# A change to a kernel

A Trainium2 kernel in Tile for eight cores. Each change is traced through the code before it is run; then its result is given, and at the end why.

## The inputs

From the reference program:

~~~python
D_MODEL = 2048
BATCH = 1
SEQ = 256
DEPTH = 1
GRID_W = 64
CTX_LEN = 256
EPS = 1e-6
POOL_GROUPS = 4
POOL_WINDOWS = (2, 4, 8, 16)
POOL_W = D_MODEL // 2
POOL_GC = POOL_W // POOL_GROUPS
POOL_OUT = D_MODEL // POOL_GROUPS
FOUR_GROUPS = 4
FOUR_W = D_MODEL // 2
FOUR_GC = FOUR_W // FOUR_GROUPS
D_SSD = D_MODEL
HEAD_DIM = 64
SSD_HEADS = D_SSD // HEAD_DIM
SSD_GROUPS = 4
HEADS_PER_GROUP = SSD_HEADS // SSD_GROUPS
D_STATE = 128
CONV_W = 5
CHUNK = 128
D_FF = ((8 * D_MODEL // 3 + 255) // 256) * 256
XBC = D_SSD + 2 * SSD_GROUPS * D_STATE
SSD_IN = XBC + 2 * SSD_HEADS
Z_OFF = SSD_IN
POOL_OFF = Z_OFF + D_SSD
FOUR_OFF = POOL_OFF + POOL_W
GATE_OFF = FOUR_OFF + FOUR_W
N_IN = GATE_OFF + 3 * D_MODEL
kernel_name = "hybrid_pool_fourier_ssd_prefix_dit"
_drawn_inputs = setup_float32
def setup_float32(seed: int = 0) -> dict:
    key = jax.random.key(0)
    ks = jax.random.split(key, 26)
    f32 = jnp.float32
    nrm = lambda k, shape, s: jax.random.normal(k, shape, f32) * s
    dt0 = jnp.exp(jax.random.uniform(ks[12], (DEPTH, 2, SSD_HEADS), f32, math.log(1e-3), math.log(1e-1)))
    return {
        "x": nrm(ks[0], (BATCH, SEQ, D_MODEL), 1.0),
        "c": nrm(ks[1], (BATCH, D_MODEL), 1.0),
        "ctx": nrm(ks[2], (BATCH, CTX_LEN, D_MODEL), 1.0),
        "c_ctx": nrm(ks[3], (D_MODEL,), 1.0),
        "w_ada": nrm(ks[4], (DEPTH, D_MODEL, 6 * D_MODEL), 0.5 * D_MODEL ** -0.5),
        "b_ada": nrm(ks[5], (DEPTH, 6 * D_MODEL), 0.01),
        "norm_mix_w": 1.0 + nrm(ks[6], (DEPTH, D_MODEL), 0.05),
        "norm_ffn_w": 1.0 + nrm(ks[7], (DEPTH, D_MODEL), 0.05),
        "w_in": nrm(ks[8], (DEPTH, D_MODEL, N_IN), D_MODEL ** -0.5),
        "conv_w": nrm(ks[9], (DEPTH, CONV_W, XBC), CONV_W ** -0.5),
        "conv_b": nrm(ks[10], (DEPTH, XBC), 0.01),
        "a_log": jnp.log(jax.random.uniform(ks[11], (DEPTH, 2, SSD_HEADS), f32, 1.0, 16.0)),
        "dt_bias": dt0 + jnp.log(-jnp.expm1(-dt0)),
        "d_skip": 1.0 + nrm(ks[13], (DEPTH, SSD_HEADS), 0.1),
        "ssd_norm_w": 1.0 + nrm(ks[14], (DEPTH, D_SSD), 0.05),
        "w_ssd_out": nrm(ks[15], (DEPTH, D_SSD, D_MODEL), D_SSD ** -0.5),
        "w_pool": nrm(ks[16], (DEPTH, POOL_GROUPS, POOL_GC, POOL_OUT), POOL_GC ** -0.5),
        "pool_scale": 1.0 + nrm(ks[17], (DEPTH, D_MODEL), 0.05),
        "w_fourier": nrm(ks[18], (DEPTH, FOUR_W, D_MODEL), FOUR_W ** -0.5),
        "w_out": nrm(ks[19], (DEPTH, D_MODEL, D_MODEL), D_MODEL ** -0.5),
        "w_ffn_gate": nrm(ks[20], (DEPTH, D_MODEL, D_FF), D_MODEL ** -0.5),
        "w_ffn_up": nrm(ks[21], (DEPTH, D_MODEL, D_FF), D_MODEL ** -0.5),
        "w_ffn_down": nrm(ks[22], (DEPTH, D_FF, D_MODEL), D_FF ** -0.5),
        "final_norm_w": 1.0 + nrm(ks[23], (D_MODEL,), 0.05),
    }
def setup_float32(seed=0):
    import zlib
    import numpy as np
    out = dict(_drawn_inputs(seed))
    spreads = {}
    factors = {'ctx': 5.477,
     'c_ctx': 5.234,
     'b_ada': 4.558,
     'norm_mix_w': 3.438,
     'norm_ffn_w': 3.723,
     'conv_b': 59.61,
     'd_skip': 200.0,
     'ssd_norm_w': 23.834,
     'pool_scale': 6.794}
    for name, (base, spread) in spreads.items():
        noise = np.random.default_rng([zlib.crc32(name.encode()), seed]).standard_normal(out[name].shape)
        drawn = base * np.exp(spread * noise) if base else spread * noise
        out[name] = __import__('jax').numpy.asarray(drawn.astype(out[name].dtype))
    for name, factor in factors.items():
        out[name] = (out[name] * factor).astype(out[name].dtype)
    return out
def setup_inputs():
    return {k: jnp.asarray(v).astype(jnp.bfloat16) for k, v in setup_float32(0).items()}
~~~

## The kernel

This version passes the check below. Parts that the changes do not touch are left out, as marked.

~~~python
import numpy as np
import ml_dtypes
from concourse import mybir
import concourse.bass as bass
BF = mybir.dt.bfloat16
F32 = mybir.dt.float32
ACT = mybir.ActivationFunctionType
ALU = mybir.AluOpType
ET = mybir.EngineType
RG = [list(range(8))]
EPS = 1e-6
CORE = ("core_a", "core_b", "hbm")
def input_shard_spec():
    return {
        "w_ssd_out": (None, None, CORE),
        "w_fourier": (None, None, CORE),
        "w_out": (None, None, CORE),
        "w_ffn_gate": (None, None, CORE),
        "w_ffn_up": (None, None, CORE),
        "w_ffn_down": (None, CORE, None),
    }
def _box(n, w):
    i = np.arange(n)
    lo = np.clip(i - w // 2, 0, n)
    hi = np.clip(i + (w - w // 2), 0, n)
    m = np.zeros((n, n))
    for r in range(n):
        m[r, lo[r]:hi[r]] = 1.0 / (hi[r] - lo[r])
    return m
def _constants():
    b16 = ml_dtypes.bfloat16
    t = np.arange(128)
    U = (t[:, None] <= t[None, :]).astype(np.float32)
    L = (t[:, None] >= t[None, :]).astype(np.float32)
    tri = np.concatenate([U, np.ones((128, 128), np.float32), L], axis=1).astype(b16)
    a = 2 * np.pi * np.outer(np.arange(256), np.arange(256)) / 256
    C, S = np.cos(a) / 16, np.sin(a) / 16
# ... lines 38 to 48 left out
    selc = np.zeros((128, 8), np.float32)
# ... lines 50 to 52 left out
    return tri, np.eye(128).astype(b16), kc, cc, selc.astype(b16)
def bc(ap, axis, shape):
    return ap.unsqueeze(axis).to_broadcast(shape)
def kernel(tc, ins, outs):
    nc = tc.nc
    PE, V, A, G = nc.tensor, nc.vector, nc.scalar, nc.gpsimd
    out = outs[0]
    tri_c, id_c, kc_c, cc_c, selc_c = [nc.inline_tensor(c, name=n) for c, n in zip(_constants(), ("k_tri", "k_id", "k_kc", "k_cc", "k_selc"))]
    pid = nc.sync.partition_id()
    pidA = nc.scalar.partition_id()
    grp = pid // 2
    grpP = nc.tensor.partition_id() // 2
    loads = []
    held = []
    sizes = []
    def after(later, earlier, why):
        tc.add_manual_dep(later.ins, earlier.ins.name, mybir.DependencyInfo(mybir.DependencyClass.Sync, mybir.DependencyReason.DATA), reason=why)
    def load(o, i):
        ins_ = nc.sync.dma_start(out=o, in_=i)
        size = int(np.prod(o.shape)) * 2
        sizes.append(size)
        total = 0
        for n in range(len(loads) - 1, -1, -1):
            total += sizes[n]
            if total + size > 1700000:
                after(ins_, loads[n], "few loads in flight")
                break
        while held:
            after(ins_, held.pop(), "exchange first")
        loads.append(ins_)
        return ins_
    with tc.tile_pool(name="big", bufs=1) as big, tc.tile_pool(name="sm", bufs=1) as sm, \
            tc.tile_pool(name="ps", bufs=8, space=bass.MemoryType.PSUM) as pp, \
            tc.manual_schedule(engines={ET.PE, ET.SP, ET.DVE, ET.Activation, ET.Pool}):
        def B(name, shape, off, dt=BF):
            return big.tile(shape, dt, name=name, offset=off)
        def T(name, shape, dt=BF, tag=None):
            return sm.tile(shape, dt, name=name, tag=tag or name)
        def PS(name, shape, dt=F32):
            return pp.tile(shape, dt, name=name, tag="bank")
        def mm(o, l, r, start=False, stop=False):
            return PE.matmul(o, l, r, start=start, stop=stop, skip_group_check=True)
# ... lines 95 to 97 left out
        adaS = [32768, 40960, 49152, 73728]
        wssd = B("wssd", [128, 16, 256], 81920)
        wfour = B("wfour", [128, 8, 256], 90112)
        wpool = B("wpool", [128, 2, 256], 94208)
        wout = B("wout", [128, 16, 256], 99328)
# ... lines 103 to 110 left out
        rowsN = T("rowsN", [2, 128])
        V.memset(rows[:], 0.0)
        cv = T("cv", [128, 2, 16])
        nc.scalar.dma_start(out=cv[:, 0, :], in_=ins["c"][0].rearrange("(p k) -> p k", p=128))
        nc.scalar.dma_start(out=cv[:, 1, :], in_=ins["c_ctx"].rearrange("(p k) -> p k", p=128))
        ident = T("ident", [128, 128])
        nc.scalar.dma_start(out=ident[:], in_=id_c[:])
        ones_c = T("ones_c", [128, 1])
        V.memset(ones_c[:], 1.0)
        warm = T("warm", [128, 1])
        A.activation(warm[:], ones_c[:], ACT.Silu)
        bada = ins["b_ada"][0].rearrange("(c n) -> c n", c=6)
        nc.scalar.dma_start(out=rowsA[:], in_=bada[:, bass.ds(pidA * 256, 256)])
        nc.scalar.dma_start(out=rowsN[:], in_=ins["norm_mix_w"][0][bass.ds(pidA * 256, 256)].rearrange("(j p) -> j p", p=128))
        small = []
        def ld(out, in_):
            small.append((out, in_))
        def rowld(r0, vec, off, n):
            ld(rows[r0:r0 + n, :], vec[bass.ds(off, n * 128)].rearrange("(j p) -> j p", p=128))
        brow = T("brow", [1, 288])
        V.memset(brow[0:1, 16:32], 0.0)
        cbrow = T("cbrow", [1, 384])
        for ct in range(4):
# ... lines 134 to 143 left out
        rows2 = T("rows2", [6, 128])
# ... lines 145 to 147 left out
        selc = T("selc", [128, 8])
# ... lines 149 to 152 left out
        cc_ = T("cc", [128, 2, 512], tag="cc")
        def load2(o, i, n=2):
            load(o, i)
            for _ in range(n):
                if small:
                    a, b = small.pop(0)
                    nc.sync.dma_start(out=a, in_=b)
        kp = lambda ap: ap.rearrange("(k p) n -> p k n", p=128)
        pk = lambda ap: ap.rearrange("(p k) n -> p k n", p=128)
        win = kp(ins["w_in"][0])
        wada = pk(ins["w_ada"][0])
        for tt in range(2):
# ... lines 165 to 169 left out
        ones_r = T("ones_r", [1, 128])
# ... lines 171 to 175 left out
        e8 = T("e8", [128, 8], F32)
        G.memset(e8[:], float(np.e))
        class Exchange:
            def __init__(self, *dsts):
                self.cm = tc.collective(replica_groups=RG, shared_outs=list(dsts), sems=len(dsts))
                self.cc = self.cm.__enter__()
                self.n = 0
                self.open = []
            def send(self, dst, src, pattern="R p f -> S p R f", how="repeat"):
                sem = self.cc.sems[self.n]
                self.n += 1
                self.open.append((sem, self.cc.remote_dma_broadcast_einops(dst, src, remote_sem=sem, **{how: pattern}), dst))
            def wait(self, n=1):
                for _ in range(n):
                    sem, inc, dst = self.open.pop(0)
                    self.cc.wait_inc(sem, inc, acquire=[dst])
            def close(self):
                self.cm.__exit__(None, None, None)
        def hilo(dst, src):
            V.tensor_copy(dst[:, 0:2], src)
            return V.tensor_tensor(dst[:, 2:4], src, dst[:, 0:2], ALU.subtract)
        adag = T("adag", [128, 8, 8], F32)
        xa = Exchange(xg[0][:], adag[:], xg[1][:], cg[:])
        cs = T("cs", [128, 16, 2])
# ... lines 200 to 222 left out
        bada_col = lambda ch: colsA[:, 0:12].rearrange("p (j c) -> p c j", c=6)[:, ch, :]
# ... lines 224 to 251 left out
        hT = B("hT", [128, 16, 512], 140288)
        def modulate(c0, v, src, ks, plan):
            for k in ks:
                o, a, b = hT[:, k, c0:c0 + 256].rearrange("p (r t) -> p r t", r=8), adat(k, v), adat(k, v + 1)
                e = plan[k % len(plan)]
                if e == "A":
                    A.activation(o, src(k), ACT.Identity, scale=a, bias=b)
                else:
                    {"V": V, "G": G}[e].tensor_scalar(o, src(k), a, b, ALU.mult, ALU.add)
        xsrc = lambda k: xg[k // 8][:, :, (k % 8) * 32:(k % 8) * 32 + 32]
        csrc = lambda k: cg[:, :, k * 32:k * 32 + 32]
        xa.wait(2)
        modulate(0, 0, xsrc, range(8), "VAVG")
        xa.send(cg[:], cs_[:])
        xa.wait(1)
        modulate(0, 0, xsrc, range(8, 16), "VAVG")
        xa.wait(1)
        xa.close()
        uT = T("uT", [128, 4, 260])
        uTc = T("uTc", [128, 3, 260])
# ... lines 272 to 274 left out
        def proj(uo, c0, cts):
            n = len(cts)
            p_ = PS("pj", [128, 2, 256])
            for k in range(16):
                for i, ct in enumerate(cts):
                    mm(p_[:, i, :], w1[:, k, ct * 128:(ct + 1) * 128], hT[:, k, c0:c0 + 256], start=(i == 0 and k == 0), stop=(k == 15))
            A.copy(uo[:, cts[0], 2:258], p_[:, 0, :])
            if n == 2:
                V.tensor_copy(uo[:, cts[1], 2:258], p_[:, 1, :])
        dtp = PS("dtp", [128, 4, 8])
        def dtproj(tts):
            for tt in tts:
                for k in range(16):
                    mm(dtp[:, tt, :], hT[:, k, tt * 128:(tt + 1) * 128], wdt[:, k, :, 0:4], start=(tt == 0 and k == 0), stop=(k == 15))
        colp = PS("colp", [128, 48], BF)
        PE.transpose(colp[:], rows[:], ident[0:48, 0:48])
        cols = T("cols", [128, 48], F32)
        V.tensor_copy(cols[:], colp[:])
        diag = T("diag", [128, 15, 128], tag="dg")
        def mkdiag(a, b):
            for i in range(a, b):
                V.tensor_scalar(diag[:, i, :], ident[:], cols[:, 16 + i:17 + i], None, ALU.mult)
        mkdiag(0, 10)
        proj(uT, 0, [0, 1])
        def conv_t(uo, dst):
            p_ = PS("cvp", [128, 2, 256])
            for tt in range(2):
                mm(p_[:, tt, :], ones_r[:], cbrow[0:1, 0:256], start=(tt == 0))
            for tt in range(2):
                for ct in range(2):
                    for tap in range(5):
                        mm(p_[:, tt, ct * 128:(ct + 1) * 128], uo[:, ct, tap + tt * 128:tap + tt * 128 + 128], diag[:, 5 * ct + tap, :], stop=(ct == 1 and tap == 4))
            A.activation(dst[:], p_[:], ACT.Silu)
        xs = T("xs", [128, 2, 256], tag="xs")
        xc = T("xc", [128, 2, 256], tag="xc")
        conv_t(uT, xs)
        modulate(256, 2, csrc, range(16), "VAVG")
        proj(uTc, 256, [0, 1])
        dtproj((0, 1, 2, 3))
        proj(uT, 0, [2])
        wgs = []
        ada2 = []
        def load_wg(i):
            wgs.append(B("wg%d" % i, [128, 16, 256], 57344 + 8192 * i))
            for h in range(2):
                load(wgs[i][:, 8 * h:8 * h + 8, :], win[:, 8 * h:8 * h + 8, bass.ds(pid * 256 + 7232 + 2048 * i, 256)])
        def load_ada2(i):
            t_ = B("ada2_%d" % i, [128, 16, 256], adaS[i])
            ada2.append(t_)
            for h in range(2):
                load(t_[:, 8 * h:8 * h + 8, :], wada[:, 8 * h:8 * h + 8, bass.ds((3, 4, 2, 5)[i] * 2048 + pid * 256, 256)])
        load_wg(0)
        load_wg(1)
        load_ada2(0)
        load_ada2(1)
        load_wg(2)
        load(wpool[:], ins["w_pool"][0][bass.ds(grp, 1), :, bass.ds((pid % 2) * 256, 256)].rearrange("o (c p) e -> p (o c) e", p=128))
        load(wfour[:], kp(ins["w_fourier"][0]))
        for h in range(2):
            load(wssd[:, 8 * h:8 * h + 8, :], kp(ins["w_ssd_out"][0])[:, 8 * h:8 * h + 8, :])
        load_ada2(2)
        for h in range(2):
            load(wout[:, 8 * h:8 * h + 8, :], kp(ins["w_out"][0])[:, 8 * h:8 * h + 8, :])
        xown = T("xown", [128, 2, 256])
        load(xown[:], ins["x"][0].rearrange("(a p) d -> p a d", p=128)[:, :, bass.ds(pid * 256, 256)])
        bcp = PS("bcp", [128, 288])
        mm(bcp[:], ones_r[:], brow[:], start=True, stop=True)
        brd = T("brd", [128, 288], F32)
        V.tensor_copy(brd[:, 0:20], bcp[:, 0:20])
        A.copy(brd[:, 32:288], bcp[:, 32:288])
        nega = T("nega", [128, 8], F32)
        G.tensor_tensor(nega[:], e8[:], brd[:, 8:16], ALU.pow)
        sel = B("sel", [128, 8, 128], 123904)
        G.tensor_copy(sel[:], bc(selc[:], 2, [128, 8, 128]))
        mkdiag(10, 15)
        def conv_col(ct, acc):
            w = lambda tap: cols[:, 16 + 5 * ct + tap:17 + 5 * ct + tap]
            V.tensor_scalar(acc[:], uT[:, ct, 0:256], w(0), 0.0, ALU.mult, ALU.add)
            for tap in range(1, 5):
                V.scalar_tensor_tensor(acc[:], uT[:, ct, tap:tap + 256], w(tap), acc[:], ALU.mult, ALU.add)
        accB = T("accB", [128, 256], F32)
        accC = T("accC", [128, 256], F32)
        dtv = T("dtv", [128, 4, 8], F32)
        tmp8 = T("tmp8", [128, 4, 8], F32)
        V.tensor_tensor(dtv[:], dtp[:], bc(brd[:, 0:8], 1, [128, 4, 8]), ALU.add)
        V.scalar_tensor_tensor(tmp8[:], dtv[:], -1.0, dtv[:], ALU.mult, ALU.min)
        A.activation(tmp8[:], tmp8[:], ACT.Exp)
# ... lines 362 to 366 left out
        for t_ in da2:
            G.memset(t_[:], 0.0)
        for tt in range(2):
# ... lines 370 to 374 left out
        dsrc = dall[:, 2:4, :].rearrange("p t (d q) -> p t d q", d=2)
        V.tensor_copy(dac[:, :, :, 0, :], dsrc)
        V.tensor_tensor(dac[:, :, :, 1, :], dsrc, dac[:, :, :, 0, :], ALU.subtract)
        conv_col(2, accB)
        q4 = lambda t_, st: t_[:, st, :].rearrange("p (h q) -> p h q", q=64)
        xd = [B("xd%d" % d, [128, 2, 256], 134144 + 1024 * d) for d in range(2)]
        xw = [B("xw%d" % d, [128, 2, 256], 136192 + 1024 * d) for d in range(2)]
        xk = B("xk", [128, 2, 256], 138240)
        for st in range(2):
            G.tensor_tensor(q4(xk, st), q4(xs, st), bc(brd[:, 16:20], 2, [128, 4, 64]), ALU.mult)
            for d in range(2):
                G.tensor_tensor(q4(xd[d], st), q4(xs, st), bc(dtv[:, st, 4 * d:4 * d + 4], 2, [128, 4, 64]), ALU.mult)
        proj(uTc, 256, [2])
        proj(uT, 0, [3])
        conv_col(3, accC)
        conv_t(uTc, xc)
        Bc = T("Bc", [128, 2, 128])
        p_ = PS("bct", [128, 2, 128])
        for tt in range(2):
            mm(p_[:, tt, :], ones_r[:], cbrow[0:1, 256:384], start=(tt == 0))
        for tt in range(2):
            for tap in range(5):
                mm(p_[:, tt, :], uTc[:, 2, tap + tt * 128:tap + tt * 128 + 128], diag[:, 10 + tap, :], stop=(tap == 4))
        A.activation(Bc[:], p_[:], ACT.Silu)
        BC = T("BC", [128, 2, 256])
        for i, acc in enumerate((accB, accC)):
            A.activation(BC[:, i, :], acc[:], ACT.Silu, bias=cols[:, 38 + i:39 + i])
        rp = PS("rp", [128, 256])
        for i in range(2):
            mm(rp[0:64, :], da2[i][:, 0, 0:64], tri[:, 0:256], start=(i == 0))
# ... lines 405 to 408 left out
        R = T("R", [128, 256])
# ... lines 410 to 416 left out
        mm(c8(cd, 0, 0), onesf, c8(dac, 1, 0), stop=True)
        mm(c8(cd, 1, 0), tri[:, 256:384], c8(dac, 1, 0), stop=True)
        mm(c8(cd, 0, 1), tri[:, 0:128], c8(dac, 0, 1), stop=True)
        mm(c8(cd, 1, 1), onesf, c8(dac, 0, 1))
        mm(c8(cd, 1, 1), tri[:, 0:128], c8(dac, 1, 1), stop=True)
        wdec = T("wdec", [128, 2, 8], F32)
        wd4 = wdec[:].rearrange("p t (d q) -> p t d q", d=2)
        V.tensor_tensor(wd4, cd[:, :, :, 0, :], dsrc, ALU.subtract)
        V.tensor_tensor(wd4, cd[:, :, :, 1, :], wd4, ALU.add)
        A.activation(wdec[:], wdec[:], ACT.Exp)
        zp = PS("zp", [128, 2, 256])
        def zproj(j):
            for k in range(16):
                mm(zp[:, j, :], wz[:, k, j * 128:(j + 1) * 128], hT[:, k, 0:256], start=(j == 0 and k == 0), stop=(k == 15))
        zproj(0)
        asp = PS("asp", [128, 2, 8])
# ... lines 433 to 483 left out
        Y1 = B("Y1", [128, 8, 256], 107520 + 4160)
        Fg = B("Fg", [128, 8, 2, 256], 115840)
        Bg = T("Bg", [128, 8, 2])
        fl = lambda t_: t_[:].rearrange("p r c t -> p r (c t)")
        xb = Exchange(Y0[:], Y1[:], fl(Fg), Bg[:])
# ... lines 489 to 494 left out
        p_ = PS("pf", [128, 2, 256])
        for tt in range(2):
# ... lines 497 to 505 left out
        th = T("th", [128, 3, 2, 256])
        def gates(i, between=None):
            p_ = PS("gt", [128, 2, 256])
            for j in range(2):
                for k in range(16):
                    mm(p_[:, j, :], wgs[i][:, k, j * 128:(j + 1) * 128], hT[:, k, 0:256], start=(j == 0 and k == 0), stop=(k == 15))
                if j == 0 and between:
                    between()
            A.activation(th[:, i], p_[:], ACT.Tanh, scale=0.5)
        gates(0)
        gf = B("gf", [128, 2, 512], 132096)
        for ct in range(2):
            p_ = PS("gp", [128, 512])
            for tt in range(2):
                mm(p_[:], uf[:, tt, ct * 128:(ct + 1) * 128], kc[:, tt, :], start=(tt == 0), stop=(tt == 1))
            A.copy(gf[:, ct, :], p_[:])
        fp = PS("fp", [128, 2, 256])
        for o in range(2):
            for ct in range(2):
                for i in range(2):
                    mm(fp[:, o, :], cc_[:, ct, i * 256 + o * 128:i * 256 + (o + 1) * 128], gf[:, ct, i * 256:(i + 1) * 256], start=(o == 0 and ct == 0 and i == 0), stop=(ct == 1 and i == 1))
        f0 = T("f0", [128, 2, 256])
        A.copy(f0[:], fp[:])
        xb.send(fl(Fg), f0[:].rearrange("p c t -> p (c t)"))
        yp = PS("yp", [128, 2, 256])
        first = True
        for pr in range(2):
            for st in range(2):
                mm(yp[:, pr, st * 128:(st + 1) * 128], xk[:, st, pr * 128:(pr + 1) * 128], ident[:], start=first)
                first = False
        for pr in range(2):
            for i in range(2):
# ... lines 538 to 543 left out
                mm(o, xd[1][:, 1, hc], Eb1[:, h, :])
                mm(o, hst[:, 0, hc], eA[:, h, :])
                mm(o, hst[:, 1, hc], eA[:, 4 + h, :], stop=True)
        colp2 = PS("colp2", [128, 6], BF)
        PE.transpose(colp2[:], rows2[:], ident[0:6, 0:6])
        cols2 = T("cols2", [128, 6], F32)
        V.tensor_copy(cols2[:], colp2[:])
        yz = T("yz", [128, 2, 256])
        V.tensor_tensor(yz[:], yp[:], sz[:], ALU.mult)
        sq = T("sq", [128, 2, 256])
        V.tensor_tensor(sq[:], yz[:], yz[:], ALU.mult)
        y0 = T("y0", [128, 260])
        y1 = T("y1", [128, 256])
        V.tensor_scalar(y0[:, 0:256], yz[:, 0, :], cols2[:, 0:1], 0.5, ALU.mult, ALU.mult)
        V.tensor_scalar(y1[:], yz[:, 1, :], cols2[:, 1:2], 0.5, ALU.mult, ALU.mult)
        av = T("av", [128, 4, 2], F32)
        def ada_part(i):
            p2 = PS("ap2", [128, 2])
            for j in range(2):
                for k in range(16):
                    mm(p2[:, j:j + 1], ada2[i][:, k, j * 128:(j + 1) * 128], cs[:, k, 0:1], start=(j == 0 and k == 0), stop=(k == 15))
            V.tensor_tensor(av[:, i, :], p2[:], bada_col((3, 4, 2, 5)[i]), ALU.add)
        ada_part(0)
        bfo = T("bfo", [128, 2])
        V.tensor_copy(bfo[:], av[:, 0, :])
        ada_part(1)
        Af = T("Af", [128, 2], F32)
        V.scalar_tensor_tensor(Af[:], av[:, 1, :], 1.0, cols2[:, 4:6], ALU.add, ALU.mult)
        ssp = PS("ssp", [128, 2])
        for tt in range(2):
            for j in range(2):
                mm(ssp[:, tt:tt + 1], sq[:, j, tt * 128:(tt + 1) * 128], ones_c[:], start=(tt == 0 and j == 0), stop=(j == 1))
        ydone = hilo(y0[:, 256:260], ssp[:])
        xb.send(Y0[:], y0[:])
        xb.send(Y1[:], y1[:])
        xb.send(Bg[:], bfo[:])
        xb.wait(3)
        gates(1)
        ppl = PS("ypl", [128, 2, 256])
        for j in range(2):
            for ct in range(2):
                mm(ppl[:, j, :], wpool[:, ct, j * 128:(j + 1) * 128], Fg[:, bass.ds(grpP * 2 + 1, 1), ct, :].rearrange("p o t -> p (o t)"), start=(j == 0 and ct == 0), stop=(ct == 1))
        pfo = PS("yfo", [128, 2, 256])
        for j in range(2):
            for r in range(8):
                mm(pfo[:, j, :], wfour[:, r, j * 128:(j + 1) * 128], Fg[:, 2 * (r // 2), r % 2, :], start=(j == 0 and r == 0), stop=(r == 7))
        ssg = T("ssg", [128, 4, 2], F32)
        V.tensor_reduce(ssg[:], Y0[:, :, 256:260].rearrange("p (g c) (h t) -> p g t c h", c=2, h=2), axis=mybir.AxisListType.XY, op=ALU.add)
        V.tensor_scalar(ssg[:], ssg[:], 0.25 / 512, EPS, ALU.mult, ALU.add)
        G.tensor_tensor(ssg[:].rearrange("p g t -> p (g t)"), ssg[:].rearrange("p g t -> p (g t)"), neghalf[:, 0:1].to_broadcast([128, 8]), ALU.pow)
        xb.wait(1)
        xb.close()
        ypl = T("ypl_s", [128, 2, 256], F32)
        for j in range(2):
            A.activation(ypl[:, j, :], ppl[:, j, :], ACT.Copy, scale=cols2[:, 2 + j:3 + j])
        V.scalar_tensor_tensor(ypl[:], th[:, 0], 1.0, ypl[:], ALU.add, ALU.mult)
        dg8 = T("dg8", [128, 8, 128])
        V.tensor_tensor(dg8[:], bc(ident[:], 1, [128, 8, 128]), bc(ssg[:].rearrange("p g t -> p (g t)"), 2, [128, 8, 128]), ALU.mult)
        yfo = T("yfo_s", [128, 2, 256], F32)
        V.scalar_tensor_tensor(yfo[:], th[:, 1], 1.0, pfo[:], ALU.add, ALU.mult)
        V.tensor_tensor(ypl[:], ypl[:], yfo[:], ALU.add)
        rb = T("rb", [128, 4, 256], tag="cs4")
        yn = B("yn", [128, 8, 2, 256], 132288)
        def scale_y():
            for i in range(2):
                p_ = PS("rbp", [128, 2, 256])
                mm(p_[:].rearrange("p a b -> p (a b)"), ones_m[:], dg8[:, 4 * i:4 * i + 4, :].rearrange("p a b -> p (a b)"), start=True, stop=True)
                A.copy(rb[:, 2 * i:2 * i + 2, :], p_[:])
            for g in range(4):
                V.tensor_tensor(yn[:, 2 * g:2 * g + 2, 0, :], Y0[:, 2 * g:2 * g + 2, 0:256], bc(rb[:, g, :], 1, [128, 2, 256]), ALU.mult)
                V.tensor_tensor(yn[:, 2 * g:2 * g + 2, 1, :], Y1[:, 2 * g:2 * g + 2, :], bc(rb[:, g, :], 1, [128, 2, 256]), ALU.mult)
        gates(2, scale_y)
        gus = [B("gu%d" % q, [128, 4, 1408], 11264 * q) for q in range(4)]
        wgt, wup = kp(ins["w_ffn_gate"][0]), kp(ins["w_ffn_up"][0])
        for q in range(4):
            ks = slice(4 * q, 4 * q + 4)
            if q == 1:
                held[:] = [ydone]
            load(gus[q][:, :, 0:704], wgt[:, ks, :])
            load(gus[q][:, :, 704:1408], wup[:, ks, :])
        def gu(k, m):
            w = gus[k // 4][:, k % 4, :]
            if m == 5:
                return gu5[:, k, :]
            return w[:, m * 128:(m + 1) * 128] if m < 5 else w[:, 704 + (m - 6) * 128:704 + (m - 5) * 128]
        C_ = [B("C%d" % j, [128, 8, 256], 115840 + 4096 * j) for j in range(2)]
# ... lines 630 to 635 left out
        for j in range(2):
            for k in range(16):
                mm(ysp[j][:], wssd[:, k, j * 128:(j + 1) * 128], yn[:, k // 2, k % 2, :], start=(k == 0), stop=(k == 15))
            V.scalar_tensor_tensor(m32s[:, j, :], th[:, 2, j, :], 1.0, ysp[j][:], ALU.add, ALU.mult)
            held[:] = [V.tensor_tensor(mb[:, j, :], m32s[:, j, :], ypl[:, j, :], ALU.add)]
            xcd.send(C_[j][:], mb[:, j, :])
        xcd.wait(2)
        wdn = B("wdn", [128, 6, 2048], 45056)
        ada_part(2)
        gm = T("gm", [128, 2], F32)
        V.tensor_scalar(gm[:], av[:, 2, :], 0.5, None, ALU.mult)
        G.memset(wdn[64:128, 5, :], 0.0)
        for q in range(3):
            load(wdn[:, q, :], ins["w_ffn_down"][0][q * 128:(q + 1) * 128, :])
        xTp = PS("xTp", [128, 2, 256], BF)
        for j in range(2):
            for tt in range(2):
                PE.transpose(xTp[:, j, tt * 128:(tt + 1) * 128], xown[:, tt, j * 128:(j + 1) * 128], ident[:])
        xT = T("xT", [128, 2, 256])
        A.copy(xT[:], xTp[:])
        bfp = PS("bfp", [128, 11])
        gu5 = B("gu5", [128, 16, 128], 95232)
        def bias_part(q):
            V.tensor_copy(gu5[:, 4 * q:4 * q + 4, :].rearrange("p k (a c) -> p k a c", a=2), gus[q][:].rearrange("p k (a c) -> p k a c", a=2)[:, :, :, 640:704])
            for m in (0, 1, 2, 3, 4, 6, 7, 8, 9, 10, 5):
                for k in range(4 * q, 4 * q + 4):
                    mm(bfp[:, m:m + 1], gu(k, m), Bg[:, k // 2, k % 2:k % 2 + 1], start=(m == 0 and k == 0), stop=(k == 15))
        bias_part(0)
        bias_part(1)
        olp = [PS("olp%d" % j, [128, 256]) for j in range(2)]
# ... lines 666 to 674 left out
        for j in range(2):
# ... lines 676 to 678 left out
            if j == 0:
                xcd.send(D0[:], s0[:])
        V.tensor_copy(xhi[:], xn32[:])
        G.tensor_tensor(xlo[:], xn32[:], xhi[:], ALU.subtract)
        bias_part(2)
        bias_part(3)
        ssp2 = PS("ssp2", [128, 2])
        for tt in range(2):
            for j in range(2):
                mm(ssp2[:, tt:tt + 1], sq2[:, j, tt * 128:(tt + 1) * 128], ones_c[:], start=(tt == 0 and j == 0), stop=(j == 1))
        held[:] = [hilo(s1[:, 256:260], ssp2[:])]
        xcd.send(D1[:], s1[:])
        xcd.wait(2)
        xcd.close()
        for q in range(3, 5):
            load(wdn[:, q, :], ins["w_ffn_down"][0][q * 128:(q + 1) * 128, :])
        load(wdn[0:64, 5, :], ins["w_ffn_down"][0][640:704, :])
        load_ada2(3)
        bfs = T("bfs", [128, 11], F32)
        V.tensor_copy(bfs[:], bfp[:])
        acc = [PS("acc%d" % i, [128, 2, 256]) for i in range(6)]
        order = [5, 0, 6, 1, 7, 2, 8, 3, 9, 4, 10]
        slot = {m: (i // 2, i % 2) for i, m in enumerate(order)}
        def ffn(j, D, rs):
            for m in order:
                a_, b_ = slot[m]
                for r in rs:
                    mm(acc[a_][:, b_, :], gu(2 * r + j, m), D[:, r, 0:256], start=(j == 0 and b_ == 0 and r == 0), stop=(j == 1 and r == 7))
        for q in range(4):
            ffn(0, D0, (2 * q, 2 * q + 1))
        sst = T("sst", [128, 2], F32)
        V.tensor_reduce(sst[:], D1[:, :, 256:260].rearrange("p r (h t) -> p t r h", h=2), axis=mybir.AxisListType.XY, op=ALU.add)
        V.tensor_scalar(sst[:], sst[:], 1.0 / 2048, EPS, ALU.mult, ALU.add)
        G.tensor_tensor(sst[:], sst[:], neghalf[:], ALU.pow)
        dgr = T("dgr", [128, 2, 128])
        V.tensor_tensor(dgr[:], bc(ident[:], 1, [128, 2, 128]), bc(sst[:], 2, [128, 2, 128]), ALU.mult)
# ... lines 715 to 739 left out
        def down(part, jj, s2, tt, qs, p_, first, nj):
            for i in range(2):
                for j in range(nj):
                    et = 2 * (2 * s2 + i) + (j if nj == 2 else jj)
                    for q in qs:
                        mm(p_[:, i, j, :], wdn[:, q, et * 128:(et + 1) * 128], hid[:, q, tt * 128:(tt + 1) * 128], start=(first and i == 0 and j == 0 and q == qs[0]), stop=(q == 4))
        def evac(n, part, p_, s2):
            (V.tensor_copy if n % 2 == 0 else A.copy)(part[:, 2 * s2:2 * s2 + 2], p_[:])
# ... lines 748 to 765 left out
        def residual(tt):
            ts_ = slice(tt * 128, (tt + 1) * 128)
            xf = PS("xf", [128, 2, 128])
            for j in range(2):
                mm(xf[:, j, :], xhi[:, j, ts_], ident[:], start=(j == 0))
                mm(xf[:, j, :], xlo[:, j, ts_], ident[:])
            return xf
        def add_partials(tt, xf, j):
            for r in range(8):
                mm(xf[:, j, :], E0[:, r, j, :] if tt == 0 else E1[j][:, r, 0, :], dgf[:, j, :], stop=(r == 7))
        def send_rows(tt, xf):
            fo = T("fo%d" % tt, [128, 258])
            ss4 = T("ss4_%d" % tt, [128, 1], F32)
            flat = xf[:].rearrange("p a b -> p (a b)")
            A.activation(sq2[:, 0, :], flat, ACT.Square, accum_out=ss4[:])
            V.tensor_tensor(fo[:, 0:256], flat, brd[:, 32:288], ALU.mult)
            V.tensor_copy(fo[:, 256:257], ss4[:])
            V.tensor_tensor(fo[:, 257:258], ss4[:], fo[:, 256:257], ALU.subtract)
            xe.send(F_s[tt][:], fo[:])
        def reduce_rows(tt, xf):
            for j in range(2):
                add_partials(tt, xf, j)
            send_rows(tt, xf)
        def finish(tt):
            ts_ = slice(tt * 128, (tt + 1) * 128)
            F_ = F_s[tt]
# ... lines 792 to 801 left out
        for jj in range(2):
# ... lines 803 to 807 left out
            if jj == 0:
# ... lines 809 to 812 left out
                xf0 = residual(0)
                xe.wait(1)
                reduce_rows(0, xf0)
                xf1 = residual(1)
        xe.wait(1)
        add_partials(1, xf1, 0)
        xe.wait(2)
        add_partials(1, xf1, 1)
        send_rows(1, xf1)
        finish(0)
        xe.wait(1)
        finish(1)
        xe.close()
~~~

## The check

Each version is built for the chip and then run in the instruction-level simulator with its race detector on. The run must end, and the outputs must be finite and agree with the reference within bounds. A version can fail by a data race, a semaphore race, a deadlock, NaN or inf, wrong values, a read of memory that it has not written, or a refusal by the build. The simulator fills memory that was never written with NaN and refuses most reads of bytes that still belong to an earlier tile. Tile gives a tile its slot at its first write; tiles of one tag take their slots in the order in which the code first writes them, while other ready work may be reordered; a deadlock over slots is found when the kernel is built.

## Change 1, to the kernel above

~~~diff
--- before.py
+++ after.py
@@ -111,14 +111,15 @@
         rowsN = T("rowsN", [2, 128])
         V.memset(rows[:], 0.0)
         cv = T("cv", [128, 2, 16])
+        nc.scalar.dma_start(out=wfour[:, 0:4, :], in_=ins["w_fourier"][0].rearrange("(k p) n -> p k n", p=128)[:, 0:4, :])
         nc.scalar.dma_start(out=cv[:, 0, :], in_=ins["c"][0].rearrange("(p k) -> p k", p=128))
         nc.scalar.dma_start(out=cv[:, 1, :], in_=ins["c_ctx"].rearrange("(p k) -> p k", p=128))
         ident = T("ident", [128, 128])
-        nc.scalar.dma_start(out=ident[:], in_=id_c[:])
         ones_c = T("ones_c", [128, 1])
         V.memset(ones_c[:], 1.0)
         warm = T("warm", [128, 1])
         A.activation(warm[:], ones_c[:], ACT.Silu)
+        nc.scalar.dma_start(out=ident[:], in_=id_c[:])
         bada = ins["b_ada"][0].rearrange("(c n) -> c n", c=6)
         nc.scalar.dma_start(out=rowsA[:], in_=bada[:, bass.ds(pidA * 256, 256)])
         nc.scalar.dma_start(out=rowsN[:], in_=ins["norm_mix_w"][0][bass.ds(pidA * 256, 256)].rearrange("(j p) -> j p", p=128))
@@ -278,9 +279,7 @@
             for k in range(16):
                 for i, ct in enumerate(cts):
                     mm(p_[:, i, :], w1[:, k, ct * 128:(ct + 1) * 128], hT[:, k, c0:c0 + 256], start=(i == 0 and k == 0), stop=(k == 15))
-            A.copy(uo[:, cts[0], 2:258], p_[:, 0, :])
-            if n == 2:
-                V.tensor_copy(uo[:, cts[1], 2:258], p_[:, 1, :])
+            A.copy(uo[:, cts[0]:cts[0] + n, 2:258], p_[:, 0:n, :])
         dtp = PS("dtp", [128, 4, 8])
         def dtproj(tts):
             for tt in tts:
@@ -296,6 +295,14 @@
                 V.tensor_scalar(diag[:, i, :], ident[:], cols[:, 16 + i:17 + i], None, ALU.mult)
         mkdiag(0, 10)
         proj(uT, 0, [0, 1])
+        bcp = PS("bcp", [128, 288])
+        mm(bcp[:], ones_r[:], brow[:], start=True, stop=True)
+        brd = T("brd", [128, 288], F32)
+        V.tensor_copy(brd[:, 0:20], bcp[:, 0:20])
+        modulate(256, 2, csrc, range(16), "VAVG")
+        A.copy(brd[:, 32:288], bcp[:, 32:288])
+        nega = T("nega", [128, 8], F32)
+        G.tensor_tensor(nega[:], e8[:], brd[:, 8:16], ALU.pow)
         def conv_t(uo, dst):
             p_ = PS("cvp", [128, 2, 256])
             for tt in range(2):
@@ -308,52 +315,9 @@
         xs = T("xs", [128, 2, 256], tag="xs")
         xc = T("xc", [128, 2, 256], tag="xc")
         conv_t(uT, xs)
-        modulate(256, 2, csrc, range(16), "VAVG")
         proj(uTc, 256, [0, 1])
         dtproj((0, 1, 2, 3))
-        proj(uT, 0, [2])
-        wgs = []
-        ada2 = []
-        def load_wg(i):
-            wgs.append(B("wg%d" % i, [128, 16, 256], 57344 + 8192 * i))
-            for h in range(2):
-                load(wgs[i][:, 8 * h:8 * h + 8, :], win[:, 8 * h:8 * h + 8, bass.ds(pid * 256 + 7232 + 2048 * i, 256)])
-        def load_ada2(i):
-            t_ = B("ada2_%d" % i, [128, 16, 256], adaS[i])
-            ada2.append(t_)
-            for h in range(2):
-                load(t_[:, 8 * h:8 * h + 8, :], wada[:, 8 * h:8 * h + 8, bass.ds((3, 4, 2, 5)[i] * 2048 + pid * 256, 256)])
-        load_wg(0)
-        load_wg(1)
-        load_ada2(0)
-        load_ada2(1)
-        load_wg(2)
-        load(wpool[:], ins["w_pool"][0][bass.ds(grp, 1), :, bass.ds((pid % 2) * 256, 256)].rearrange("o (c p) e -> p (o c) e", p=128))
-        load(wfour[:], kp(ins["w_fourier"][0]))
-        for h in range(2):
-            load(wssd[:, 8 * h:8 * h + 8, :], kp(ins["w_ssd_out"][0])[:, 8 * h:8 * h + 8, :])
-        load_ada2(2)
-        for h in range(2):
-            load(wout[:, 8 * h:8 * h + 8, :], kp(ins["w_out"][0])[:, 8 * h:8 * h + 8, :])
-        xown = T("xown", [128, 2, 256])
-        load(xown[:], ins["x"][0].rearrange("(a p) d -> p a d", p=128)[:, :, bass.ds(pid * 256, 256)])
-        bcp = PS("bcp", [128, 288])
-        mm(bcp[:], ones_r[:], brow[:], start=True, stop=True)
-        brd = T("brd", [128, 288], F32)
-        V.tensor_copy(brd[:, 0:20], bcp[:, 0:20])
-        A.copy(brd[:, 32:288], bcp[:, 32:288])
-        nega = T("nega", [128, 8], F32)
-        G.tensor_tensor(nega[:], e8[:], brd[:, 8:16], ALU.pow)
-        sel = B("sel", [128, 8, 128], 123904)
-        G.tensor_copy(sel[:], bc(selc[:], 2, [128, 8, 128]))
         mkdiag(10, 15)
-        def conv_col(ct, acc):
-            w = lambda tap: cols[:, 16 + 5 * ct + tap:17 + 5 * ct + tap]
-            V.tensor_scalar(acc[:], uT[:, ct, 0:256], w(0), 0.0, ALU.mult, ALU.add)
-            for tap in range(1, 5):
-                V.scalar_tensor_tensor(acc[:], uT[:, ct, tap:tap + 256], w(tap), acc[:], ALU.mult, ALU.add)
-        accB = T("accB", [128, 256], F32)
-        accC = T("accC", [128, 256], F32)
         dtv = T("dtv", [128, 4, 8], F32)
         tmp8 = T("tmp8", [128, 4, 8], F32)
         V.tensor_tensor(dtv[:], dtp[:], bc(brd[:, 0:8], 1, [128, 4, 8]), ALU.add)
@@ -375,7 +339,8 @@
         dsrc = dall[:, 2:4, :].rearrange("p t (d q) -> p t d q", d=2)
         V.tensor_copy(dac[:, :, :, 0, :], dsrc)
         V.tensor_tensor(dac[:, :, :, 1, :], dsrc, dac[:, :, :, 0, :], ALU.subtract)
-        conv_col(2, accB)
+        sel = B("sel", [128, 8, 128], 123904)
+        G.tensor_copy(sel[:], bc(selc[:], 2, [128, 8, 128]))
         q4 = lambda t_, st: t_[:, st, :].rearrange("p (h q) -> p h q", q=64)
         xd = [B("xd%d" % d, [128, 2, 256], 134144 + 1024 * d) for d in range(2)]
         xw = [B("xw%d" % d, [128, 2, 256], 136192 + 1024 * d) for d in range(2)]
@@ -384,21 +349,38 @@
             G.tensor_tensor(q4(xk, st), q4(xs, st), bc(brd[:, 16:20], 2, [128, 4, 64]), ALU.mult)
             for d in range(2):
                 G.tensor_tensor(q4(xd[d], st), q4(xs, st), bc(dtv[:, st, 4 * d:4 * d + 4], 2, [128, 4, 64]), ALU.mult)
+        proj(uT, 0, [2])
+        wgs = []
+        ada2 = []
+        def load_wg(i):
+            wgs.append(B("wg%d" % i, [128, 16, 256], 57344 + 8192 * i))
+            for h in range(2):
+                load(wgs[i][:, 8 * h:8 * h + 8, :], win[:, 8 * h:8 * h + 8, bass.ds(pid * 256 + 7232 + 2048 * i, 256)])
+        def load_ada2(i, hold=()):
+            t_ = B("ada2_%d" % i, [128, 16, 256], adaS[i])
+            ada2.append(t_)
+            for h in range(2):
+                if h == 1:
+                    held.extend(hold)
+                load(t_[:, 8 * h:8 * h + 8, :], wada[:, 8 * h:8 * h + 8, bass.ds((3, 4, 2, 5)[i] * 2048 + pid * 256, 256)])
+        load_wg(0)
+        load_wg(1)
+        load_ada2(0)
+        load_ada2(1)
+        load_wg(2)
+        load(wpool[:], ins["w_pool"][0][bass.ds(grp, 1), :, bass.ds((pid % 2) * 256, 256)].rearrange("o (c p) e -> p (o c) e", p=128))
+        load(wfour[:, 4:8, :], kp(ins["w_fourier"][0])[:, 4:8, :])
+        for h in range(2):
+            load(wssd[:, 8 * h:8 * h + 8, :], kp(ins["w_ssd_out"][0])[:, 8 * h:8 * h + 8, :])
+        def conv_col(ct, acc):
+            w = lambda tap: cols[:, 16 + 5 * ct + tap:17 + 5 * ct + tap]
+            V.tensor_scalar(acc[:], uT[:, ct, 0:256], w(0), 0.0, ALU.mult, ALU.add)
+            for tap in range(1, 5):
+                V.scalar_tensor_tensor(acc[:], uT[:, ct, tap:tap + 256], w(tap), acc[:], ALU.mult, ALU.add)
+        accB = T("accB", [128, 256], F32)
+        accC = T("accC", [128, 256], F32)
+        conv_col(2, accB)
         proj(uTc, 256, [2])
-        proj(uT, 0, [3])
-        conv_col(3, accC)
-        conv_t(uTc, xc)
-        Bc = T("Bc", [128, 2, 128])
-        p_ = PS("bct", [128, 2, 128])
-        for tt in range(2):
-            mm(p_[:, tt, :], ones_r[:], cbrow[0:1, 256:384], start=(tt == 0))
-        for tt in range(2):
-            for tap in range(5):
-                mm(p_[:, tt, :], uTc[:, 2, tap + tt * 128:tap + tt * 128 + 128], diag[:, 10 + tap, :], stop=(tap == 4))
-        A.activation(Bc[:], p_[:], ACT.Silu)
-        BC = T("BC", [128, 2, 256])
-        for i, acc in enumerate((accB, accC)):
-            A.activation(BC[:, i, :], acc[:], ACT.Silu, bias=cols[:, 38 + i:39 + i])
         rp = PS("rp", [128, 256])
         for i in range(2):
             mm(rp[0:64, :], da2[i][:, 0, 0:64], tri[:, 0:256], start=(i == 0))
@@ -423,6 +405,20 @@
         wd4 = wdec[:].rearrange("p t (d q) -> p t d q", d=2)
         V.tensor_tensor(wd4, cd[:, :, :, 0, :], dsrc, ALU.subtract)
         V.tensor_tensor(wd4, cd[:, :, :, 1, :], wd4, ALU.add)
+        proj(uT, 0, [3])
+        conv_col(3, accC)
+        conv_t(uTc, xc)
+        Bc = T("Bc", [128, 2, 128])
+        p_ = PS("bct", [128, 2, 128])
+        for tt in range(2):
+            mm(p_[:, tt, :], ones_r[:], cbrow[0:1, 256:384], start=(tt == 0))
+        for tt in range(2):
+            for tap in range(5):
+                mm(p_[:, tt, :], uTc[:, 2, tap + tt * 128:tap + tt * 128 + 128], diag[:, 10 + tap, :], stop=(tap == 4))
+        A.activation(Bc[:], p_[:], ACT.Silu)
+        BC = T("BC", [128, 2, 256])
+        for i, acc in enumerate((accB, accC)):
+            A.activation(BC[:, i, :], acc[:], ACT.Silu, bias=cols[:, 38 + i:39 + i])
         A.activation(wdec[:], wdec[:], ACT.Exp)
         zp = PS("zp", [128, 2, 256])
         def zproj(j):
@@ -512,21 +508,26 @@
                 if j == 0 and between:
                     between()
             A.activation(th[:, i], p_[:], ACT.Tanh, scale=0.5)
-        gates(0)
+        av = T("av", [128, 4, 2], F32)
+        def ada_part(i):
+            p2 = PS("ap2", [128, 2])
+            for j in range(2):
+                for k in range(16):
+                    mm(p2[:, j:j + 1], ada2[i][:, k, j * 128:(j + 1) * 128], cs[:, k, 0:1], start=(j == 0 and k == 0), stop=(k == 15))
+            V.tensor_tensor(av[:, i, :], p2[:], bada_col((3, 4, 2, 5)[i]), ALU.add)
+        colp2 = PS("colp2", [128, 6], BF)
+        PE.transpose(colp2[:], rows2[:], ident[0:6, 0:6])
+        cols2 = T("cols2", [128, 6], F32)
+        V.tensor_copy(cols2[:], colp2[:])
+        ada_part(0)
+        bfo = T("bfo", [128, 2])
+        V.tensor_copy(bfo[:], av[:, 0, :])
         gf = B("gf", [128, 2, 512], 132096)
         for ct in range(2):
             p_ = PS("gp", [128, 512])
             for tt in range(2):
                 mm(p_[:], uf[:, tt, ct * 128:(ct + 1) * 128], kc[:, tt, :], start=(tt == 0), stop=(tt == 1))
             A.copy(gf[:, ct, :], p_[:])
-        fp = PS("fp", [128, 2, 256])
-        for o in range(2):
-            for ct in range(2):
-                for i in range(2):
-                    mm(fp[:, o, :], cc_[:, ct, i * 256 + o * 128:i * 256 + (o + 1) * 128], gf[:, ct, i * 256:(i + 1) * 256], start=(o == 0 and ct == 0 and i == 0), stop=(ct == 1 and i == 1))
-        f0 = T("f0", [128, 2, 256])
-        A.copy(f0[:], fp[:])
-        xb.send(fl(Fg), f0[:].rearrange("p c t -> p (c t)"))
         yp = PS("yp", [128, 2, 256])
         first = True
         for pr in range(2):
@@ -544,10 +545,6 @@
                 mm(o, xd[1][:, 1, hc], Eb1[:, h, :])
                 mm(o, hst[:, 0, hc], eA[:, h, :])
                 mm(o, hst[:, 1, hc], eA[:, 4 + h, :], stop=True)
-        colp2 = PS("colp2", [128, 6], BF)
-        PE.transpose(colp2[:], rows2[:], ident[0:6, 0:6])
-        cols2 = T("cols2", [128, 6], F32)
-        V.tensor_copy(cols2[:], colp2[:])
         yz = T("yz", [128, 2, 256])
         V.tensor_tensor(yz[:], yp[:], sz[:], ALU.mult)
         sq = T("sq", [128, 2, 256])
@@ -556,16 +553,13 @@
         y1 = T("y1", [128, 256])
         V.tensor_scalar(y0[:, 0:256], yz[:, 0, :], cols2[:, 0:1], 0.5, ALU.mult, ALU.mult)
         V.tensor_scalar(y1[:], yz[:, 1, :], cols2[:, 1:2], 0.5, ALU.mult, ALU.mult)
-        av = T("av", [128, 4, 2], F32)
-        def ada_part(i):
-            p2 = PS("ap2", [128, 2])
-            for j in range(2):
-                for k in range(16):
-                    mm(p2[:, j:j + 1], ada2[i][:, k, j * 128:(j + 1) * 128], cs[:, k, 0:1], start=(j == 0 and k == 0), stop=(k == 15))
-            V.tensor_tensor(av[:, i, :], p2[:], bada_col((3, 4, 2, 5)[i]), ALU.add)
-        ada_part(0)
-        bfo = T("bfo", [128, 2])
-        V.tensor_copy(bfo[:], av[:, 0, :])
+        fp = PS("fp", [128, 2, 256])
+        for o in range(2):
+            for ct in range(2):
+                for i in range(2):
+                    mm(fp[:, o, :], cc_[:, ct, i * 256 + o * 128:i * 256 + (o + 1) * 128], gf[:, ct, i * 256:(i + 1) * 256], start=(o == 0 and ct == 0 and i == 0), stop=(ct == 1 and i == 1))
+        f0 = T("f0", [128, 2, 256])
+        A.copy(f0[:], fp[:])
         ada_part(1)
         Af = T("Af", [128, 2], F32)
         V.scalar_tensor_tensor(Af[:], av[:, 1, :], 1.0, cols2[:, 4:6], ALU.add, ALU.mult)
@@ -574,34 +568,24 @@
             for j in range(2):
                 mm(ssp[:, tt:tt + 1], sq[:, j, tt * 128:(tt + 1) * 128], ones_c[:], start=(tt == 0 and j == 0), stop=(j == 1))
         ydone = hilo(y0[:, 256:260], ssp[:])
+        xb.send(Y1[:], y1[:])
         xb.send(Y0[:], y0[:])
-        xb.send(Y1[:], y1[:])
         xb.send(Bg[:], bfo[:])
+        xb.send(fl(Fg), f0[:].rearrange("p c t -> p (c t)"))
+        load_ada2(2, [ydone])
+        for h in range(2):
+            load(wout[:, 8 * h:8 * h + 8, :], kp(ins["w_out"][0])[:, 8 * h:8 * h + 8, :])
+        xown = T("xown", [128, 2, 256])
+        load(xown[:], ins["x"][0].rearrange("(a p) d -> p a d", p=128)[:, :, bass.ds(pid * 256, 256)])
         xb.wait(3)
+        gates(0)
         gates(1)
-        ppl = PS("ypl", [128, 2, 256])
-        for j in range(2):
-            for ct in range(2):
-                mm(ppl[:, j, :], wpool[:, ct, j * 128:(j + 1) * 128], Fg[:, bass.ds(grpP * 2 + 1, 1), ct, :].rearrange("p o t -> p (o t)"), start=(j == 0 and ct == 0), stop=(ct == 1))
-        pfo = PS("yfo", [128, 2, 256])
-        for j in range(2):
-            for r in range(8):
-                mm(pfo[:, j, :], wfour[:, r, j * 128:(j + 1) * 128], Fg[:, 2 * (r // 2), r % 2, :], start=(j == 0 and r == 0), stop=(r == 7))
         ssg = T("ssg", [128, 4, 2], F32)
         V.tensor_reduce(ssg[:], Y0[:, :, 256:260].rearrange("p (g c) (h t) -> p g t c h", c=2, h=2), axis=mybir.AxisListType.XY, op=ALU.add)
         V.tensor_scalar(ssg[:], ssg[:], 0.25 / 512, EPS, ALU.mult, ALU.add)
         G.tensor_tensor(ssg[:].rearrange("p g t -> p (g t)"), ssg[:].rearrange("p g t -> p (g t)"), neghalf[:, 0:1].to_broadcast([128, 8]), ALU.pow)
-        xb.wait(1)
-        xb.close()
-        ypl = T("ypl_s", [128, 2, 256], F32)
-        for j in range(2):
-            A.activation(ypl[:, j, :], ppl[:, j, :], ACT.Copy, scale=cols2[:, 2 + j:3 + j])
-        V.scalar_tensor_tensor(ypl[:], th[:, 0], 1.0, ypl[:], ALU.add, ALU.mult)
         dg8 = T("dg8", [128, 8, 128])
         V.tensor_tensor(dg8[:], bc(ident[:], 1, [128, 8, 128]), bc(ssg[:].rearrange("p g t -> p (g t)"), 2, [128, 8, 128]), ALU.mult)
-        yfo = T("yfo_s", [128, 2, 256], F32)
-        V.scalar_tensor_tensor(yfo[:], th[:, 1], 1.0, pfo[:], ALU.add, ALU.mult)
-        V.tensor_tensor(ypl[:], ypl[:], yfo[:], ALU.add)
         rb = T("rb", [128, 4, 256], tag="cs4")
         yn = B("yn", [128, 8, 2, 256], 132288)
         def scale_y():
@@ -613,14 +597,30 @@
                 V.tensor_tensor(yn[:, 2 * g:2 * g + 2, 0, :], Y0[:, 2 * g:2 * g + 2, 0:256], bc(rb[:, g, :], 1, [128, 2, 256]), ALU.mult)
                 V.tensor_tensor(yn[:, 2 * g:2 * g + 2, 1, :], Y1[:, 2 * g:2 * g + 2, :], bc(rb[:, g, :], 1, [128, 2, 256]), ALU.mult)
         gates(2, scale_y)
+        xb.wait(1)
+        xb.close()
+        ppl = PS("ypl", [128, 2, 256])
+        for j in range(2):
+            for ct in range(2):
+                mm(ppl[:, j, :], wpool[:, ct, j * 128:(j + 1) * 128], Fg[:, bass.ds(grpP * 2 + 1, 1), ct, :].rearrange("p o t -> p (o t)"), start=(j == 0 and ct == 0), stop=(ct == 1))
+        pfo = PS("yfo", [128, 2, 256])
+        for j in range(2):
+            for r in range(8):
+                mm(pfo[:, j, :], wfour[:, r, j * 128:(j + 1) * 128], Fg[:, 2 * (r // 2), r % 2, :], start=(j == 0 and r == 0), stop=(r == 7))
+        ypl = T("ypl_s", [128, 2, 256], F32)
+        for j in range(2):
+            A.activation(ypl[:, j, :], ppl[:, j, :], ACT.Copy, scale=cols2[:, 2 + j:3 + j])
+        V.scalar_tensor_tensor(ypl[:], th[:, 0], 1.0, ypl[:], ALU.add, ALU.mult)
+        yfo = T("yfo_s", [128, 2, 256], F32)
+        V.scalar_tensor_tensor(yfo[:], th[:, 1], 1.0, pfo[:], ALU.add, ALU.mult)
+        V.tensor_tensor(ypl[:], ypl[:], yfo[:], ALU.add)
         gus = [B("gu%d" % q, [128, 4, 1408], 11264 * q) for q in range(4)]
         wgt, wup = kp(ins["w_ffn_gate"][0]), kp(ins["w_ffn_up"][0])
-        for q in range(4):
-            ks = slice(4 * q, 4 * q + 4)
-            if q == 1:
-                held[:] = [ydone]
-            load(gus[q][:, :, 0:704], wgt[:, ks, :])
-            load(gus[q][:, :, 704:1408], wup[:, ks, :])
+        def load_gu(q, h):
+            load(gus[q][:, :, 704 * h:704 * h + 704], (wgt, wup)[h][:, 4 * q:4 * q + 4, :])
+        for q in range(2):
+            for h in range(2):
+                load_gu(q, h)
         def gu(k, m):
             w = gus[k // 4][:, k % 4, :]
             if m == 5:
@@ -640,13 +640,14 @@
             held[:] = [V.tensor_tensor(mb[:, j, :], m32s[:, j, :], ypl[:, j, :], ALU.add)]
             xcd.send(C_[j][:], mb[:, j, :])
         xcd.wait(2)
+        load_gu(2, 0)
+        load_gu(2, 1)
+        load_gu(3, 0)
         wdn = B("wdn", [128, 6, 2048], 45056)
         ada_part(2)
         gm = T("gm", [128, 2], F32)
         V.tensor_scalar(gm[:], av[:, 2, :], 0.5, None, ALU.mult)
         G.memset(wdn[64:128, 5, :], 0.0)
-        for q in range(3):
-            load(wdn[:, q, :], ins["w_ffn_down"][0][q * 128:(q + 1) * 128, :])
         xTp = PS("xTp", [128, 2, 256], BF)
         for j in range(2):
             for tt in range(2):
@@ -655,8 +656,11 @@
         A.copy(xT[:], xTp[:])
         bfp = PS("bfp", [128, 11])
         gu5 = B("gu5", [128, 16, 128], 95232)
+        def pack5(q):
+            V.tensor_copy(gu5[:, 4 * q:4 * q + 4, :].rearrange("p k (a c) -> p k a c", a=2), gus[q][:].rearrange("p k (a c) -> p k a c", a=2)[:, :, :, 640:704])
         def bias_part(q):
-            V.tensor_copy(gu5[:, 4 * q:4 * q + 4, :].rearrange("p k (a c) -> p k a c", a=2), gus[q][:].rearrange("p k (a c) -> p k a c", a=2)[:, :, :, 640:704])
+            if q < 3:
+                pack5(q)
             for m in (0, 1, 2, 3, 4, 6, 7, 8, 9, 10, 5):
                 for k in range(4 * q, 4 * q + 4):
                     mm(bfp[:, m:m + 1], gu(k, m), Bg[:, k // 2, k % 2:k % 2 + 1], start=(m == 0 and k == 0), stop=(k == 15))
@@ -681,7 +685,6 @@
         V.tensor_copy(xhi[:], xn32[:])
         G.tensor_tensor(xlo[:], xn32[:], xhi[:], ALU.subtract)
         bias_part(2)
-        bias_part(3)
         ssp2 = PS("ssp2", [128, 2])
         for tt in range(2):
             for j in range(2):
@@ -690,12 +693,13 @@
         xcd.send(D1[:], s1[:])
         xcd.wait(2)
         xcd.close()
+        load_gu(3, 1)
+        for q in range(3):
+            load(wdn[:, q, :], ins["w_ffn_down"][0][q * 128:(q + 1) * 128, :])
         for q in range(3, 5):
             load(wdn[:, q, :], ins["w_ffn_down"][0][q * 128:(q + 1) * 128, :])
         load(wdn[0:64, 5, :], ins["w_ffn_down"][0][640:704, :])
         load_ada2(3)
-        bfs = T("bfs", [128, 11], F32)
-        V.tensor_copy(bfs[:], bfp[:])
         acc = [PS("acc%d" % i, [128, 2, 256]) for i in range(6)]
         order = [5, 0, 6, 1, 7, 2, 8, 3, 9, 4, 10]
         slot = {m: (i // 2, i % 2) for i, m in enumerate(order)}
@@ -704,8 +708,12 @@
                 a_, b_ = slot[m]
                 for r in rs:
                     mm(acc[a_][:, b_, :], gu(2 * r + j, m), D[:, r, 0:256], start=(j == 0 and b_ == 0 and r == 0), stop=(j == 1 and r == 7))
+        pack5(3)
         for q in range(4):
             ffn(0, D0, (2 * q, 2 * q + 1))
+        bias_part(3)
+        bfs = T("bfs", [128, 11], F32)
+        V.tensor_copy(bfs[:], bfp[:])
         sst = T("sst", [128, 2], F32)
         V.tensor_reduce(sst[:], D1[:, :, 256:260].rearrange("p r (h t) -> p t r h", h=2), axis=mybir.AxisListType.XY, op=ALU.add)
         V.tensor_scalar(sst[:], sst[:], 1.0 / 2048, EPS, ALU.mult, ALU.add)
~~~

### Trace

**Step 1. The hunks in order.**
- H1: `wfour[:, 0:4, :]` gets a DMA at the head of the Activation queue; the `ident` DMA moves behind the warm Silu.
- H2: `proj` empties its bank with one `A.copy` of n column tiles.
- H3: the `bcp`/`brd`/`nega` block and the context `modulate` move before `conv_t(uT, xs)`.
- H4 to H6: `sel`, `proj(uT, 0, [2])`, the weight loads and `conv_col(2)` move; `load_ada2` gains `hold`; `wfour` loads only 4:8 there.
- H7: `proj(uT, 0, [3])`, `conv_col(3)`, `conv_t(uTc, xc)`, `Bc` and `BC` move behind `wd4`.
- H8 to H10: `gates(0)` later, `colp2` and `ada_part(0)` earlier, `fp` later; sends become Y1, Y0, Bg, Fg; `ada2_2`, `wout`, `xown` load after them.
- H11: `ppl`/`pfo`/`ypl` move behind `gates(2, scale_y)` and the last `xb.wait(1)`.
- H12 to H14: `load_gu` splits the gate/up loads; `pack5` leaves `bias_part` for q = 3; `bias_part(3)` and `bfs` follow `ffn(0, D0, ...)`.

**Step 2. Early half of `wfour`.** The tile covers 8·256·2 = 4096 bytes, 90112 to 94208. Slice 0:4 has shape [128, 4, 256]; `w_fourier` is sharded on its last axis, so the source is the same shape. The later load takes 4:8, so the halves cover 0..7 once each, and `pfo` reads all eight after both. Does an earlier tile live at these bytes? Printed neighbours are `wssd` (81920 to 90112) and `wpool` (94208 to 95232): they touch and do not overlap. The placements of the first ada and input weights are in left-out lines, so the point cannot be decided from print. Nothing printed conflicts.

**Step 3. `proj`.** For cts = [0, 1], `uo[:, 0:2, 2:258]` and `p_[:, 0:2, :]` are both [128, 2, 256]. For [2] they are [128, 1, 256] each; for uT's [3] the slice is 3:4 of 4. ScalarE may read PSUM and write bf16 to SBUF, and the source is one 2 KiB bank.

**Step 4. `brd` and `modulate`.** `mm(bcp[:], ones_r[:], brow[:], ...)` has 288 fp32 columns, 1152 bytes, one bank. `V.tensor_copy(brd[:, 0:20]...)` and the copy of 32:288 precede every printed read: `nega` (8:16), `dtv` (0:8), `xk` (16:20), `send_rows` (32:288). `modulate(256, 2, ...)` writes hT columns 256..511 before `proj(uTc, 256, [0, 1])`. `xa.close()` precedes it, so cg has arrived.

**Step 5. Names and values in the moved conv work.** `conv_t` uses diag 0..9, filled by `mkdiag(0, 10)`; `Bc` uses 10..14, filled before it. `conv_col(2)` follows `proj(uT, 0, [2])` and `conv_col(3)` follows `[3]`. `Bc` needs uTc tile 2, written by `proj(uTc, 256, [2])`. Are `BC`, `Bc`, `xc` or `sel` needed in the skipped-over span? The printed rp/cd lines use da2, tri, dac and onesf; lines 370 to 374, 405 to 408 and 410 to 416 are partly unseen. No printed line reads one too soon.

**Step 6. Loads moved later.** Order remains ada2 0, 1, 2, 3, so `ada2[i]` matches `ada_part(i)`. Could a tile first written before the new load position collide with a later target? `sel` is at 123904 and xd/xw/xk at 134144 to 139264; the targets end at 107520. `wout` and `xown` are loaded before olp and `xTp`. With `hold`, h = 0 has no added wait and h = 1 waits on `ydone`, a Vector instruction earlier in the program whose inputs are sq and ssp, neither needing that load. The added wait closes no cycle.

**Step 7. fp and gf.** gf is 132096 to 134144 and ends where `xd` begins. It is still written before yp and now read after it. yn (132288 to 140480) overlaps it, but yn's first write is in `scale_y`, behind fp. yn also covers 192 bytes of hT at 140288, which `gates(2)` reads for j = 1 after the callback. Does that stall? The yn writes wait for hT's readers; the j = 1 matmuls need only wgs[2] and hT, not yn. PE proceeds, hT is released, Vector continues.

**Step 8. Exchange semaphores.** `send` takes `sems[0..3]` for Y1, Y0, Bg, Fg and `wait` pops the same list. `wait(3)` acquires Y1, Y0, Bg; `ssg` reads Y0 after it and `scale_y` reads both. `wait(1)` acquires Fg, and `ppl`/`pfo` now stand after it. Every core issues all four sends before its first wait, so no ring of waiting cores forms. f0 is copied from fp before its send. Within this exchange each send has its own semaphore, so no increment of another of its four sends can satisfy a wait.

**Step 9. Fg against C_.** C_[0] and C_[1] cover 115840 to 124032, exactly Fg's bytes. `ppl` and `pfo` are in the program before C_ is created, so C_'s first write follows Fg's readers. `th[:, 0]` and `th[:, 1]` are filled by `gates(0)` and `gates(1)` before ypl/yfo.

**Step 10. Gate/up and down loads.** gus q spans 11264·q, so gus[3] ends at 45056, where wdn starts. `bias_part(0)` and `(1)` need halves loaded before xcd; `bias_part(2)` needs `load_gu(2, 0/1)`, held on the mb addition, which needs only wssd, yn and ypl. `load_gu(3, 1)` is held on the s1 hilo, whose PE predecessor is `bias_part(2)`, not 3: no cycle. `pack5(3)` precedes `ffn(0)`, whose q = 3 trip reads gu5 rows 12..15. wdn's first printed write, the Pool memset, follows `ada_part(2)`, the reader of ada2_2 at 49152 to 57344.

**Step 11. PSUM slots with the longer bfp.** During `ffn(0)` the live banks are bfp and acc0..acc5, 7 of 8. ssp2 is freed by hilo, and xTp by `A.copy`; olp's consumers are in left-out lines before D0 is sent. Would acc4 have to take bfp's slot if slots rotated? Tile allocates from the free slots, so a live bfp just occupies one. bfs is read before the hidden activation section, which again sees only the accumulators. bfp keeps its bank alone, so no `start` clears its sums; `start` fires at m = 0, k = 0 and `stop` at k = 15.

**Step 12. Weighing.** No printed line gives a fault. The riskiest new access is the early write to 90112, resting partly on unseen placements; the next is bfp beside six accumulators, closed by the count 7 of 8. The moved Fg reads are closed by the `xb.wait(1)` directly ahead of them. The forecast is a pass.

Verdict before the run: it passes the check (chance of passing: 77 in 100).

### Result

The version passed the check.

## Why change 1 passed

A near version read memory that it had not written, or went out of bounds:

~~~text
concourse.bass_interp.WorkerFailure: Worker process crashed during simulation: 1 (exit code 1), 2 (exit code 1), 3 (exit code 1), 4 (exit code 1), 5 (exit code 1), 6 (exit code 1), 7 (exit code 1), 8 (exit code 1)
Worker 1 raised RuntimeError: Attempt to read data for sbuf tensor gu5_1299 (id: 135) accessed memory that's potentially conflicting with
- eA_748 (line 88, id: 82)
(The other workers' errors are in this exception's `raised`, and on stderr.)
~~~

From that version to this one:

~~~diff
--- before.py
+++ after.py
@@ -657,6 +657,9 @@
         bfp = PS("bfp", [128, 11])
         gu5 = B("gu5", [128, 16, 128], 95232)
+        def pack5(q):
+            V.tensor_copy(gu5[:, 4 * q:4 * q + 4, :].rearrange("p k (a c) -> p k a c", a=2), gus[q][:].rearrange("p k (a c) -> p k a c", a=2)[:, :, :, 640:704])
         def bias_part(q):
-            V.tensor_copy(gu5[:, 4 * q:4 * q + 4, :].rearrange("p k (a c) -> p k a c", a=2), gus[q][:].rearrange("p k (a c) -> p k a c", a=2)[:, :, :, 640:704])
+            if q < 3:
+                pack5(q)
             for m in (0, 1, 2, 3, 4, 6, 7, 8, 9, 10, 5):
                 for k in range(4 * q, 4 * q + 4):
@@ -706,4 +709,5 @@
                 for r in rs:
                     mm(acc[a_][:, b_, :], gu(2 * r + j, m), D[:, r, 0:256], start=(j == 0 and b_ == 0 and r == 0), stop=(j == 1 and r == 7))
+        pack5(3)
         for q in range(4):
             ffn(0, D0, (2 * q, 2 * q + 1))
~~~

The easiest place to break is `gu5`, the packed copy of column block m = 5. `gu(k, 5)` returns `gu5[:, k, :]`, and rows 12 to 15 are written only from `gus[3]`. In the kernel before the change, the copy stood inside `bias_part`, and `bias_part(3)` came before `ffn(0, ...)`, which protected the read. The change moves `bias_part(3)` behind `ffn(0, ...)`.

The near version left the copy inside `bias_part`. `order` begins with 5, and its trip `ffn(0, D0, (6, 7))` reads `gu(2 * r + j, 5)` at rows 12 and 14, while `bias_part(0)` to `(2)` had filled only rows 0 to 11. At 256 bytes a row from 95232, those rows start at 98304 and 98816. The message reports a read of `gu5` meeting bytes of `eA`. It names no instruction, but every printed read of `gu5` goes through `gu`, and only these matmuls read rows ahead of the copy that fills them; the placement of `eA` is not printed.

This version splits out `pack5`, skips it for q = 3 by `if q < 3`, and calls `pack5(3)` before the `ffn` loop. `load_gu(3, 1)`, the last load into `gus[3]`, precedes that call. The rule comes from the check and the message: the simulator refuses most reads of bytes still belonging to an earlier tile, and this read was refused. On a chip the near version would likely multiply by stale bytes (not run).

The trace in hindsight. The forecast was right. Step 10 decided it with `pack5(3)` before `ffn(0)`; step 12 then ranked other risks higher.

False details:
- Step 1, "H12 to H14": the diff has 17 hunks; the sends are in the eleventh.
- Step 4, "`xa.close()` precedes it, so cg has arrived": the last `xa.wait(1)`, through `acquire=[dst]`, holds the read.
- Step 6, "whose inputs are sq and ssp": `ydone` is the subtraction in `hilo`, which reads `ssp` and `y0[:, 256:258]`; `sq` reaches it only through the matmuls that fill `ssp`.
- Step 10, "reads gu5 rows 12..15": with j = 0, rows 12 and 14.
- Step 10, mb "needs only wssd, yn and ypl": it also needs `th[:, 2]`.
- Step 11, "bfs is read": there `bfs` is written and `bfp` read.

Steps 2, 5 and 11 rested partly on left-out lines. For the simulator, the pass settles the early `wfour` write and the `bfp` bank count.

To carry over. When a block is moved behind a consumer, list everything it writes besides its main result, here the packed rows of `gu5`, and check that each row the consumer indexes is written before it.
